# A change to a kernel

A Trainium2 kernel in Tile for eight cores. Each change is traced through the code before it is run; then its result is given, and at the end why.

## The inputs

From the reference program:

~~~python
D_MODEL = 1024
BATCH = 1
SEQ = 1024
DEPTH = 1
GRID_W = 64
MEM_LEN = 256
BRANCH_W = D_MODEL // 2
N_BRANCH = 3
DN_HEADS = 4
DN_HEAD_DIM = BRANCH_W // DN_HEADS
DN_CHUNK = 64
CONV_W = 5
CONV_PAD = CONV_W // 2
ATT_HEADS = 8
ATT_KV_HEADS = 2
ATT_GROUP = ATT_HEADS // ATT_KV_HEADS
ATT_HEAD_DIM = BRANCH_W // ATT_HEADS
ROPE_AXIS_DIM = ATT_HEAD_DIM // 2
ROPE_PAIRS = ROPE_AXIS_DIM // 2
ROPE_THETA = 10000.0
Q_BLOCK = 128
X_HEADS = 4
X_HEAD_DIM = BRANCH_W // X_HEADS
D_FF = 4 * D_MODEL
EPS = 1e-6
DN_QKV_COLS = 3 * BRANCH_W
DN_Z_COLS = BRANCH_W
DN_BETA_COLS = 2 * DN_HEADS
DN_ALPHA_COLS = 2 * DN_HEADS
ATT_Q_COLS = ATT_HEADS * ATT_HEAD_DIM
ATT_KV_COLS = ATT_KV_HEADS * ATT_HEAD_DIM
X_Q_COLS = X_HEADS * X_HEAD_DIM
GATE_COLS = N_BRANCH * D_MODEL
IN_SPLITS = (DN_QKV_COLS, DN_Z_COLS, DN_BETA_COLS, DN_ALPHA_COLS, ATT_Q_COLS, ATT_KV_COLS, ATT_KV_COLS, X_Q_COLS, GATE_COLS)
IN_COLS = sum(IN_SPLITS)
~~~

## The kernel

This version passes the check below. Parts that the changes do not touch are left out, as marked.

~~~python
import numpy as np
import ml_dtypes
import concourse.bass as bass
from concourse import mybir
from concourse.libnrt import PhysicalAddress, get_dma_mask_from_physical, logical_to_physical_core_id
F32 = mybir.dt.float32
BF = mybir.dt.bfloat16
ACT = mybir.ActivationFunctionType
ALU = mybir.AluOpType
AX = mybir.AxisListType
GROUPS = [list(range(8))]
EPS = 1e-6
def input_shard_spec():
    return {}
def _tables():
    bf = ml_dtypes.bfloat16
    p = np.arange(128)
    eye = np.eye(128, dtype=np.float32)
    rev = eye[::-1].copy()
    le = (p[:, None] <= p[None, :]).astype(np.float32)
    gt = (p[:, None] > p[None, :]).astype(np.float32)
    ones = np.ones((128, 128), np.float32)
# ... lines 23 to 29 left out
    cb = np.concatenate([eye, rev, ones, le, gt, np.tile(neg, (1, 4))] + masks, axis=1).astype(bf)
# ... lines 31 to 38 left out
        ss = np.stack([s, -s], 2).reshape(1024, 64)
# ... lines 40 to 46 left out
def blk(j):
    return slice(j * 128, (j + 1) * 128)
def flat(ap):
    return ap.rearrange("p a b -> p (a b)")
def tri(ap, a):
    return ap.rearrange("p (a b) -> p a b", a=a)
def kernel(tc, ins, outs):
# ... lines 54 to 57 left out
    pid = nc.partition_id()
# ... lines 59 to 61 left out
    def pool(name, side, **kw):
        with tc.using_default_side(side):
            cm = tc.sbuf_pool(name=name, **kw)
            return cm, cm.__enter__()
    cst_cm, cst = pool("cst", left, bufs=1)
    wst_cm, wst = pool("wst", left, bufs=5)
    p1b_cm, p1b = pool("p1b", right, bufs=1)
    p1a_cm, p1a = pool("p1a", left, bufs=1)
    ps_cm = tc.psum_pool(name="ps", bufs=1)
    ps = ps_cm.__enter__()
    def PM(nm, dt=F32):
        return ps.tile([128, 512 if dt == F32 else 1024], dt, tag="mm", bufs=4, name=nm)
    def PF(nm, dt=F32):
        return ps.tile([128, 512 if dt == F32 else 1024], dt, tag="fl", bufs=4, name=nm)
    mm = nc.tensor.matmul
    tp = nc.tensor.transpose
    tt = nc.vector.tensor_tensor
    stt = nc.vector.scalar_tensor_tensor
    ts = nc.vector.tensor_scalar
    act = nc.scalar.activation
    gtt = nc.gpsimd.tensor_tensor
    def row8(ap):
        return ap.unsqueeze(1).to_broadcast([128, 8, 128])
    def col(ap, n=8, m=128):
        return ap.unsqueeze(2).to_broadcast([128, n, m])
    one1 = cst.tile([1, 2], F32, name="one1")
    nc.vector.memset(one1[:], 1.0)
    act(one1[:, 1:2], one1[:, 0:1], ACT.Sqrt)
    perm = cst.tile([128, 128], BF, name="perm")
    nc.sync.dma_start(out=perm[:], in_=perm_d[bass.ds(dr, 1), :, :].rearrange("o p f -> p (o f)"))
    cb = cst.tile([128, 2048], BF, name="cb")
    ident, revI, ones_b = cb[:, 0:128], cb[:, 128:256], cb[:, 256:384]
    ULb, UGb = cb[:, 384:512], cb[:, 512:640]
    neg4 = cb[:, 640:1152]
    def lmask(l):
        return cb[:, 1152 + 128 * l:1280 + 128 * l]
    wqkv = [p1a.tile([128, 8, 128], BF, name="wqkv%d" % i) for i in range(3)]
    pc = p1a.tile([128, 3, 516], BF, name="pc")
    diag = p1a.tile([128, 3, 5, 128], BF, name="diag")
    xT = p1a.tile([128, 8, 1024], BF, name="xT")
    R = p1a.tile([128, 514], F32, name="R")
    wxq = p1a.tile([128, 8, 128], BF, name="wxq")
    qr = p1a.tile([128, 16, 64], BF, name="qr")
    rows = p1a.tile([39, 128], BF, name="rows")
# ... lines 106 to 109 left out
    scb = cst.tile([128, 2], BF, name="scb")
    scal = cst.tile([128, 4], F32, name="scal")
    nc.scalar.dma_start(out=scb[:, 0:1], in_=ins["dn_a_log"][0, bass.ds(dr, 1), bass.ds(hd, 1)].to_broadcast([128, 1]))
    nc.scalar.dma_start(out=scb[:, 1:2], in_=ins["dn_dt_bias"][0, bass.ds(dr, 1), bass.ds(hd, 1)].to_broadcast([128, 1]))
    nc.scalar.dma_start(out=scal[:, 0:1], in_=flag_d[bass.ds(dr, 1), :].to_broadcast([128, 1]))
    qkw = cst.tile([128, 2, 64], F32, name="qkw")
    nc.gpsimd.dma_start(out=qkw[:, 0], in_=ins["q_norm_w"][0:1, :].to_broadcast([128, 64]))
    nc.gpsimd.dma_start(out=qkw[:, 1], in_=ins["k_norm_w"][0:1, :].to_broadcast([128, 64]))
    def wcols(c0, n):
        return w_in[0, :, bass.ds(c0, n)].rearrange("(k p) c -> p k c", p=128)
    xts = []
    xbig = [wst.tile([128, 4, 1024], BF, tag="w", name="xt") for _ in range(2)]
    for j in range(8):
        t = xbig[j // 4][:, j % 4]
        nc.sync.dma_start(out=t, in_=x[0, bass.ds((j + dr * (7 - 2 * j)) * 128, 128), :])
        xts.append(t)
        if j == 1:
            nc.sync.dma_start(out=cb[:, 0:384], in_=cb_d[:, 0:384])
        if j == 4:
            nc.sync.dma_start(out=wqkv[1][:], in_=wcols(hd * 128 + 512, 128))
    watt = p1a.tile([128, 8, 194], BF, name="watt")
    nc.sync.dma_start(out=watt[:, :, 0:64], in_=wcols(pid * 64 + 2064, 64))
    nc.sync.dma_start(out=watt[:, :, 64:128], in_=wcols((pid // 4) * 64 + 2576, 64))
    nc.sync.dma_start(out=watt[:, :, 128:192], in_=wcols((pid // 4) * 64 + 2704, 64))
    nc.sync.dma_start(out=watt[:, :, 192:193], in_=wcols(dr * 4 + hd + 2048, 1), allow_slow_non_contiguous=True)
    nc.sync.dma_start(out=watt[:, :, 193:194], in_=wcols(dr * 4 + hd + 2056, 1), allow_slow_non_contiguous=True)
    cf = cst.tile([128, 512], F32, name="cf")
    nc.sync.dma_start(out=cf[:], in_=cf_d[:, :])
    U_le, U_gt, ones_f, ident_f = [cf[:, blk(i)] for i in range(4)]
    nc.sync.dma_start(out=cb[:, 384:2048], in_=cb_d[:, 384:2048])
    rope = p1a.tile([128, 2, 8, 64], F32, name="rope")
    xown = cst.tile([128, 1024], BF, name="xown")
    mts = [p1b.tile([128, 1024], BF, tag="memt", bufs=2, name="memt") for _ in range(2)]
    wkv = p1b.tile([128, 8, 256], BF, name="wkv")
    xsel = cst.tile([128, 256], BF, name="xsel")
    dnw = cst.tile([128, 128], BF, name="dnw")
    fnw = cst.tile([128, 1024], BF, name="fnw")
    def late_loads(tok):
        def ld(dst, src, c):
            nc.gpsimd.tensor_copy(c, tok)
            nc.sync.dma_start(out=dst, in_=src)
        ld(rope[:].rearrange("p a b c -> p (a b c)"), rope_d[bass.ds(dr, 1), :, :].rearrange("o p f -> p (o f)"), rope[0:1, 0, 0, 0:1])
        ld(wqkv[0][:], wcols(hd * 128, 128), wqkv[0][0:1, 0, 0:1])
        ld(wqkv[2][:], wcols(hd * 128 + 1024, 128), wqkv[2][0:1, 0, 0:1])
        ld(xown[:], x[0, bass.ds(pid * 128, 128), :], xown[0:1, 0:1])
        ld(wxq[:], wcols(hd * 128 + 2832, 128), wxq[0:1, 0, 0:1])
        for j in range(2):
            ld(mts[j][:], mem[0, j * 128:(j + 1) * 128, :], mts[j][0:1, 0:1])
        for a in range(2):
            ld(wkv[:, :, blk(a)], ins["w_mem_kv"][0, :, bass.ds(hd * 128 + 512 * a, 128)].rearrange("(k p) c -> p k c", p=128), wkv[0:1, 0, 128 * a:128 * a + 1])
        ld(xsel[:], xsel_d[bass.ds(pid // 4, 1), :, :].rearrange("o p f -> p (o f)"), xsel[0:1, 0:1])
        ld(dnw[:], ins["dn_norm_w"][0:1, :].to_broadcast([128, 128]), dnw[0:1, 0:1])
        ld(fnw[:], ins["final_norm_w"][:].unsqueeze(0).to_broadcast([128, 1024]), fnw[0:1, 0:1])
    gch = []
    def load_gate(after=None):
        c = len(gch)
        t = wst.tile([128, 8, 512], BF, tag="w", bufs=5, name="wg")
        c0 = 1536 if c == 0 else 3344 + 512 * (c - 1)
        if after is not None:
            nc.gpsimd.tensor_copy(t[0:1, 0, 0:1], after)
        nc.sync.dma_start(out=t[:], in_=w_in[0, :, c0:c0 + 512].rearrange("(k p) c -> p k c", p=128))
        gch.append(t)
    wbr, wo = {}, []
    def load_br(n, pl, bufs):
        t = pl.tile([128, 4, 1024], BF, tag="w", bufs=bufs, name="wb")
        src = ins["w_branch"][0, n]
        if n == 1:
            for m, h in enumerate((0, 1, 4, 5)):
                nc.sync.dma_start(out=t[0:64, m], in_=src[h * 64:h * 64 + 64, :])
                nc.sync.dma_start(out=t[64:128, m], in_=src[h * 64 + 128:h * 64 + 192, :])
        else:
            nc.sync.dma_start(out=t[:], in_=src.rearrange("(k p) c -> p k c", p=128))
        wbr[n] = t
    wup, wdn = [], []
    def load_up(pl, bufs):
        c = len(wup)
        t = pl.tile([128, 8, 512], BF, tag="w", bufs=bufs, name="wup")
        return wup.append(t), t, ins["w_up"][0, :, c * 512:(c + 1) * 512].rearrange("(k p) c -> p k c", p=128)
    def load_dn(pl, bufs):
        c = len(wdn)
        t = pl.tile([128, 4, 1024], BF, tag="w", bufs=bufs, name="wdn")
        return wdn.append(t), t, ins["w_down"][0, c * 512:(c + 1) * 512, :].rearrange("(k p) c -> p k c", p=128)
    def load(f, pl, bufs, after=None):
        _, t, src = f(pl, bufs)
        if after is not None:
            nc.scalar.copy(t[0:1, 0, 0:1], after)
        nc.sync.dma_start(out=t[:], in_=src)
    Ya = cst.tile([128, 8, 192], BF, name="Ya")
    Yo = cst.tile([128, 8, 128], BF, name="Yo")
    Ra = cst.tile([128, 8, 192], BF, name="Ra")
    Ro = cst.tile([128, 8, 128], BF, name="Ro")
    gT = cst.tile([128, 3, 8, 128], BF, name="gT")
    zs = cst.tile([128, 4, 128], BF, name="zs")
    xoT = cst.tile([128, 8, 128], BF, name="xoT")
    wvec = cst.tile([128, 39], F32, name="wvec")
    wmix, wmem, wffn = wvec[:, 0:8], wvec[:, 8:16], wvec[:, 16:24]
    nhalf = cst.tile([128, 16], F32, name="nhalf")
    nc.gpsimd.memset(nhalf[:], -0.5)
    epsc = cst.tile([128, 1], F32, name="epsc")
    nc.gpsimd.memset(epsc[:], EPS)
    nc.gpsimd.memset(pc[:, :, 0:2], 0.0)
    def rsq(o, i, n, scale):
        nc.gpsimd.tensor_scalar(o, i, scale, EPS, ALU.mult, ALU.add)
        gtt(o, o, nhalf[:, 0:n], ALU.pow)
    sm = cst.tile([128, 12, 8], F32, name="sm")
    sp, g, nal, bet, bk2, kbs, vbs = [sm[:, i] for i in range(7)]
    nc.vector.tensor_copy(scal[:, 1:3], scb[:])
    ss = cst.tile([128, 16], F32, name="ss")
    rs = cst.tile([128, 16], F32, name="rs")
    def sumsq(t, c, on_act):
        jk = p1a.tile([128, 1024], BF, tag="junk", bufs=1, name="junk")
        if on_act:
            act(jk[:], t, ACT.Square, accum_out=ss[:, c:c + 1])
        else:
            nc.vector.tensor_tensor_reduce(jk[:], t, t, 1.0, 0.0, ALU.mult, ALU.add, ss[:, c:c + 1])
    def xpose(h):
        for d2 in range(4):
            pt = PM("ptx", BF)
            for dd in range(2):
                d = d2 * 2 + dd
                for j in range(4):
                    tp(pt[:, dd * 512 + j * 128:dd * 512 + j * 128 + 128], xts[4 * h + j][:, blk(d)], perm[:])
            if h == 0 and d2 == 0:
                pw = PF("prow", BF)
                tp(pw[:, 0:39], rows[:], ident[0:39, 0:39])
                nc.vector.tensor_copy(wvec[:], pw[:, 0:39])
            for dd in range(2):
                d = d2 * 2 + dd
                o = xT[:, d, h * 512:(h + 1) * 512]
                i = pt[:, dd * 512:dd * 512 + 512]
                if dd and d2 in (1, 3):
                    act(o, i, ACT.Copy, scale=wmix[:, d:d + 1])
                else:
                    ts(o, i, wmix[:, d:d + 1], None, ALU.mult)
# ... lines 244 to 249 left out
    dgr = p1a.tile([128, 2, 5, 128], BF, tag="f4", bufs=5, name="dgr")
    rhi = cst.tile([128, 2, 8], BF, name="rhi")
# ... lines 252 to 255 left out
    xh = p1a.tile([128, 8, 2], BF, name="xh")
# ... lines 257 to 260 left out
    cv = p1b.tile([128, 3, 512], BF, name="cv")
    kR = p1b.tile([128, 512], BF, name="kR")
    qvR = p1b.tile([128, 2, 512], BF, name="qvR")
    kS = p1b.tile([128, 512], BF, name="kS")
    qvS = p1b.tile([128, 2, 512], BF, name="qvS")
    qT, kT, vT = (cv[:, 0], qvR[:, 0]), (cv[:, 1], kR[:]), (cv[:, 2], qvR[:, 1])
    def bk(t, j):
        return t[j // 4][:, blk(j % 4)]
    def pair_send(dst, src, nm):
        with tc.collective(replica_groups=GROUPS, shared_outs=[dst], sems=1, stream=nm) as cc:
            (recv,) = cc.sems
            for arm in tc.SwitchCoreId([mybir.EngineType.Pool], n=128):
                rank = arm.logical % 8
                peer = logical_to_physical_core_id(arm.logical - rank + (rank ^ 1), arm.node_id_4, trn_type="TRN2")
                to = PhysicalAddress.from_phys(peer)
                mask = get_dma_mask_from_physical(int(arm) % 128, peer)
                cc.remote_dma(dst, src, remote_sem=recv, pid=to.pnc, routing_id=to.rid, dma_engine_mask=mask)
            cc.wait_inc(recv, 16, acquire=[dst])
    def qkv_proj(i):
        pp = PF("ppq") if i == 2 else PM("ppq")
        for k in range(8):
            mm(pp[:], wqkv[i][:, k], xT[:, k, 0:512], start=k == 0, stop=k == 7)
        ph = PF("pph")
        for k in range(8):
            mm(ph[:, 0:2], wqkv[i][:, k], xh[:, k], start=k == 0, stop=k == 7)
        return pp, ph
    def qkv_fin(i, t):
        pp, ph = t
        tt(pc[:, i, 2:514], pp[:], R[:, 0:512], ALU.mult)
        tt(pc[:, i, 514:516], ph[:, 0:2], R[:, 512:514], ALU.mult)
    def conv(i, snd):
        pp = PM("ppc") if i == 1 else PF("ppc")
        for t in range(5):
            mm(pp[:], diag[:, i, t], pc[:, i, t:t + 512], start=t == 0, stop=t == 4)
        act(snd[:, ::-1], pp[:], ACT.Silu)
        act(cv[:, i], pp[:], ACT.Silu)
    kp = qkv_proj(1)
    xpose(1)
    weff = cst.tile([128, 3, 5], F32, name="weff")
    wdf = cst.tile([128, 3, 5], F32, name="wdf")
    cw3 = tri(wvec[:, 24:39], 3)
    tt(wdf[:], cw3[:, :, ::-1], cw3, ALU.subtract)
    stt(flat(weff[:]), flat(wdf[:]), scal[:, 0:1], wvec[:, 24:39], ALU.mult, ALU.add)
    for i in (1, 0, 2):
        for t in range(5):
            nc.gpsimd.tensor_scalar(diag[:, i, t], ident, weff[:, i, t:t + 1], 1.0, ALU.mult, ALU.mult)
    pp = PF("prr")
    for e in range(2):
        mm(pp[:, 0:512], ones_b, flat(dgr[:, e, 0:4]), start=e == 0, stop=e == 1)
    nc.vector.tensor_copy(R[:, 0:512], pp[:, 0:512])
    pp = PF("prr")
    for e in range(2):
        mm(pp[:, 0:2], ones_b, dgr[:, e, 4, 0:2], start=e == 0, stop=e == 1)
    nc.vector.tensor_copy(R[:, 512:514], pp[:, 0:2])
    qkv_fin(1, kp)
    conv(1, kS)
    pair_send(kR[:], kS[:], "k")
    for j in range(5, 8):
        sumsq(xts[j], j, True)
    rsq(rs[:, 5:8], ss[:, 5:8], 3, 1.0 / 1024)
    late_loads(kR[0:1, 0:1])
    for _ in range(2):
        load_gate(kR[0:1, 0:1])
    act(nal[:, 0:1], scal[:, 1:2], ACT.Exp)
    permf = p1a.tile([128, 128], F32, name="permf")
    nc.vector.tensor_copy(permf[:], perm[:])
    pp = PF("prl")
    mm(pp[:, 0:8], permf[:], rs[:, 0:8], start=True, stop=True)
    rsl = cst.tile([128, 8], F32, name="rsl")
    nc.vector.tensor_copy(rsl[:], pp[:, 0:8])
    pa = p1a.tile([128, 8, 192], F32, name="pa")
    ab = cst.tile([128, 8, 2], F32, name="ab")
    pas = []
    def pa_copy(j2):
        for jj in range(2):
            j = j2 * 2 + jj
            act(pa[:, j, :], pas[j2][:, jj * 256:jj * 256 + 192], ACT.Copy, scale=rsl[:, j:j + 1])
    for j2 in range(4):
        pp = PM("ppa")
        for jj in range(2):
            j = j2 * 2 + jj
            for k in range(8):
                mm(pp[:, jj * 256:jj * 256 + 194], xT[:, k, blk(j)], watt[:, k, :], start=k == 0, stop=k == 7)
        tt(ab[:, 2 * j2:2 * j2 + 2], tri(pp[:], 2)[:, :, 192:194], col(rsl[:, 2 * j2:2 * j2 + 2], 2, 2), ALU.mult)
        pas.append(pp)
        if j2 < 2:
            pa_copy(j2)
    act(sp, ab[:, :, 1], ACT.Softplus, bias=scal[:, 2:3])
    ts(g, sp, nal[:, 0:1], -1.0, ALU.mult, ALU.mult)
    gU = p1a.tile([128, 2, 8, 128], BF, tag="f4", bufs=5, name="gU")
    ghi = cst.tile([128, 2, 8], BF, name="ghi")
    nc.vector.tensor_copy(ghi[:, 0], g)
    tt(ghi[:, 1], g, ghi[:, 0], ALU.subtract)
    for h in range(2):
        for e in range(2):
            gi = tt(gU[:, e, 4 * h:4 * h + 4], ULb.unsqueeze(1).to_broadcast([128, 4, 128]), col(ghi[:, e, 4 * h:4 * h + 4], 4), ALU.mult)
    pg = PF("pg")
    mm(pg[:, 0:8], U_le, g, start=True, stop=True)
    mm(pg[:, 8:16], U_gt, g, start=True, stop=True)
    mm(pg[:, 16:24], ones_f, g, start=True, stop=True)
    DT = p1b.tile([128, 8, 128], BF, name="DT")
    D = p1a.tile([128, 8, 128], BF, name="D")
    eg = cst.tile([128, 24], F32, name="eg")
    act(eg[:], pg[:, 0:24], ACT.Exp)
    act(bet, ab[:, :, 0], ACT.Tanh, scale=0.5)
    ts(bet, bet, 0.5, 0.5, ALU.mult, ALU.add)
    for h in range(2):
        pp = PM("pD")
        for j in range(4):
            for e in range(2):
                mm(pp[:, blk(j)], gU[:, e, 4 * h + j], UGb, start=e == 0, stop=False)
            mm(pp[:, blk(j)], neg4[:, 0:128], ident, start=False, stop=True)
        dex = act(flat(D[:, 4 * h:4 * h + 4]), pp[:], ACT.Exp)
    with tc.issue_after(dex.ins):
        for j2 in (2, 3):
            pa_copy(j2)
    for h in range(2):
        pp = PF("pdt")
        for e in range(2):
            mm(pp[:], UGb, flat(gU[:, e, 4 * h:4 * h + 4]), start=e == 0, stop=False)
        mm(pp[:], ident, neg4, start=False, stop=True)
        act(flat(DT[:, 4 * h:4 * h + 4]), pp[:], ACT.Exp)
    for i in (0, 2):
        qkv_fin(i, qkv_proj(i))
    conv(0, qvS[:, 0])
    conv(2, qvS[:, 1])
    pair_send(qvR[:], qvS[:], "qv")
    load_gate(qvR[0:1, 0, 0:1])
    for _ in range(4):
        load_gate()
    for n in (0, 1):
        load_br(n, wst, 5)
    f4 = lambda nm: p1a.tile([128, 8, 2, 64], F32, tag="f4", bufs=5, name=nm)
    cwc, cws, qks, qn = f4("cwc"), f4("cws"), f4("qks"), f4("qn")
    for a, c in enumerate((cwc, cws)):
        for b in range(2):
            gtt(c[:, :, b], rope[:, a], qkw[:, b].unsqueeze(1).to_broadcast([128, 8, 64]), ALU.mult)
    qk = pa[:, :, 0:128].rearrange("p a (b c) -> p a b c", b=2)
    act(qks[:], qk, ACT.Square)
    ssq = cst.tile([128, 16], F32, name="ssq")
    nc.vector.tensor_reduce(ssq[:], qks[:].rearrange("p a b c -> p (a b) c"), AX.X, ALU.add)
    rsq(ssq[:], ssq[:], 16, 1.0 / 64)
    vaug = p1b.tile([128, 8, 65], BF, name="vaug")
    nc.gpsimd.tensor_copy(vaug[:, :, 0:64], pa[:, :, 128:192])
    nc.gpsimd.memset(vaug[:, :, 64:65], 1.0)
    ksq = p1a.tile([128, 2, 512], BF, tag="sq", bufs=2, name="ksq")
    nn = cst.tile([128, 16], F32, name="nn")
    kth = cst.tile([128, 16], F32, name="kth")
    kq = cst.tile([128, 8], F32, name="kq")
    GD = p1a.tile([128, 8, 128], BF, name="GD")
    L = p1b.tile([128, 8, 128], BF, name="L")
    LTm = [p1a.tile([128, 8, 128], BF, tag="sq", bufs=2, name="Lm0")]
    T = p1b.tile([128, 8, 128], BF, name="T")
    TT = p1b.tile([128, 8, 128], BF, name="TT")
    for h in range(2):
        sl = slice(4 * h, 4 * h + 4)
        tt(ksq[:, h], kT[h], kT[h], ALU.mult)
        pn = PF("pn")
        for j in range(4):
            mm(pn[:, j:j + 1], ksq[:, h, blk(j)], ones_b[:, 0:1], start=True, stop=True)
        pl = PM("plt")
        for j in range(4):
            mm(pl[:, blk(j)], kT[h][:, blk(j)], kT[h][:, blk(j)], start=True, stop=True)
        tt(flat(GD[:, sl]), pl[:], flat(D[:, sl]), ALU.mult)
        ts(nn[:, sl], pn[:, 0:4], EPS, None, ALU.add)
        nc.vector.reciprocal(kq[:, sl], nn[:, sl])
        tt(bk2[:, sl], bet[:, sl], kq[:, sl], ALU.mult)
        tt(kbs[:, sl], bk2[:, sl], eg[:, sl], ALU.mult)
        li = tt(L[:, sl], GD[:, sl], col(bk2[:, sl], 4), ALU.mult)
        tt(LTm[0][:, sl], L[:, sl], lmask(0).unsqueeze(1).to_broadcast([128, 4, 128]), ALU.mult)
        tt(T[:, sl], ident.unsqueeze(1).to_broadcast([128, 4, 128]), LTm[0][:, sl], ALU.subtract)
        pt = PM("ptt", BF)
        for j in range(4):
            tp(pt[:, blk(j)], T[:, 4 * h + j], ident)
        nc.scalar.copy(flat(TT[:, sl]), pt[:, 0:512])
    gtt(kth[:, 0:8], nn[:, 0:8], nhalf[:, 0:8], ALU.pow)
    gtt(vbs, bet, kth[:, 0:8], ALU.mult)
    nP2 = [p1b.tile([128, 8, 128], BF, tag="nP", bufs=3, name="nP") for _ in range(3)]
    def halves(t, h, b):
        v = flat(t[:, 4 * h:4 * h + 4]).rearrange("p (m t b) -> p t m b", t=2, b=b)
        return v[:, 0], v[:, 1]
    def pview(ap, b):
        return ap.rearrange("p (m b) -> p m b", b=b)
    def zero_half(l):
        for h in range(2):
            nc.gpsimd.memset(halves(nP2[l % 3], h, 1 << l)[0], 0.0)
    for l in range(1, 4):
        zero_half(l)
    for l in range(1, 7):
        m = p1b.tile([128, 8, 128], BF, tag="ltm", bufs=6, name="LTm")
        if l < 4:
            for h in range(2):
                tt(m[:, 4 * h:4 * h + 4], L[:, 4 * h:4 * h + 4], lmask(l).unsqueeze(1).to_broadcast([128, 4, 128]), ALU.mult)
        else:
            for h in range(2):
                gtt(m[:, 4 * h:4 * h + 4], L[:, 4 * h:4 * h + 4], lmask(l).unsqueeze(1).to_broadcast([128, 4, 128]), ALU.mult)
        LTm.append(m)
    def odd(ap, b, w):
        return ap.rearrange("p (m t b) -> p t m b", t=2, b=b)[:, w]
    for l in range(1, 7):
        b = 1 << l
        nP = nP2[l % 3]
        for h in range(2):
            pp = PM("pinv")
            for j in range(4):
                mm(pp[:, j * 64:j * 64 + 64], LTm[l][:, 4 * h + j], odd(TT[:, 4 * h + j], b, 1), start=True, stop=True)
            nc.scalar.mul(halves(nP, h, b)[1], pview(pp[:, 0:256], b), -1.0)
        for h in range(2):
            if l < 6:
                p3 = PM("pinv3")
                for j in range(4):
                    mm(p3[:, j * 64:j * 64 + 64], T[:, 4 * h + j], odd(nP[:, 4 * h + j], b, 1), start=True, stop=True)
                e = halves(TT, h, b)[1]
                p4 = PM("pinv2")
                for j in range(4):
                    mm(p4[:, j * 64:j * 64 + 64], nP[:, 4 * h + j], odd(T[:, 4 * h + j], b, 0), start=True, stop=True)
                tt(e, pview(p3[:, 0:256], b), e, ALU.add)
                e = halves(T, h, b)[0]
                tt(e, pview(p4[:, 0:256], b), e, ALU.add)
            else:
                p3 = PM("pinv3")
                for j in range(4):
                    mm(p3[:, j * 64:j * 64 + 64], T[:, 4 * h + j], odd(nP[:, 4 * h + j], b, 1), start=True, stop=True)
                e = halves(TT, h, b)[1]
                tt(e, pview(p3[:, 0:256], b), e, ALU.add)
        if l < 4:
            zero_half(l + 3)
    for b in range(2):
      with tc.issue_after(gi.ins):
        tt(qn[:, :, b], pa[:, :, b * 64:b * 64 + 64], tri(ssq[:], 8)[:, :, b].unsqueeze(2).to_broadcast([128, 8, 64]), ALU.mult)
    mg4 = "p a b c -> p (a b c)"
    gtt(qks[:].rearrange(mg4), qn[:].rearrange(mg4), cwc[:].rearrange(mg4), ALU.mult)
    gtt(qn[:].rearrange(mg4), qn[:].rearrange(mg4), cws[:].rearrange(mg4), ALU.mult)
    xqT = p1b.tile([128, 512], BF, name="xqT")
    pp = PF("pxq")
    for k in range(8):
        mm(pp[:], wxq[:, k], xT[:, k, 0:512], start=k == 0, stop=k == 7)
    with tc.issue_after(li.ins):
        tt(xqT[:], pp[:], R[:, 0:512], ALU.mult)
    hx = "p a b (x h c) -> p (a b x) h c"
    o5 = qr[:].rearrange("p a (x h c) -> p (a x) h c", x=2, h=2)
    t5 = qks[:].rearrange(hx, x=2, h=2)
    s5 = qn[:].rearrange(hx, x=2, h=2)
    with tc.issue_after(li.ins):
        for hh in range(2):
            tt(o5[:, :, hh], t5[:, :, hh], s5[:, :, 1 - hh], ALU.add)
    qsq = p1a.tile([128, 1024], BF, tag="sq", bufs=2, name="qsq")
    for h in range(2):
        tt(qsq[:, h * 512:(h + 1) * 512], qT[h], qT[h], ALU.mult)
    pq = PM("pnq")
    for j in range(8):
        mm(pq[:, j:j + 1], qsq[:, blk(j)], ones_b[:, 0:1], start=True, stop=True)
    ts(nn[:, 8:16], pq[:, 0:8], EPS, 128.0, ALU.add, ALU.mult)
    gtt(kth[:, 8:16], nn[:, 8:16], nhalf[:, 8:16], ALU.pow)
    with tc.issue_after(dex.ins):
        sumsq(xown[:], 10, True)
        for j in range(2):
            sumsq(mts[j][:], 8 + j, True)
    with tc.issue_after(li.ins):
        rsq(rs[:, 8:11], ss[:, 8:11], 3, 1.0 / 1024)
    xo = p1a.tile([128, 1024], BF, tag="junk", bufs=1, name="xo")
    hTo = cst.tile([128, 8, 128], BF, tag="acc", bufs=1, name="hTo")
    act(xo[:], xown[:], ACT.Copy, scale=rs[:, 10:11])
    pt = PF("pto", BF)
    for d in range(8):
        tp(pt[:, blk(d)], xo[:, blk(d)], ident)
    with tc.issue_after(li.ins):
        tt(hTo[:], tri(pt[:], 8), col(wmix), ALU.mult)
    aqT = p1b.tile([65, 1024], BF, name="aqT")
    akT = p1b.tile([65, 1024], BF, name="akT")
    nc.gpsimd.memset(akT[64:65, :], 1.0)
    for b, dst in ((0, aqT), (1, akT)):
        pt = PF("pta", BF)
        for j in range(8):
            tp(pt[0:64, blk(j)], qr[:, 2 * j + b], ident)
        nc.scalar.copy(dst[0:64, :], pt[0:64, :])
    p1a_cm.__exit__(None, None, None)
    wup_cm, wupp = pool("wup", left, bufs=3, reuse_waits="tile")
    load_br(2, wupp, 3)
    for c in range(2):
        t = wupp.tile([128, 4, 1024], BF, tag="w", bufs=3, name="wo")
        nc.sync.dma_start(out=t[:], in_=ins["w_out"][0, c * 512:(c + 1) * 512, :].rearrange("(k p) c -> p k c", p=128))
        wo.append(t)
    p1d_cm, p1d = pool("p1d", right, bufs=1, reuse_waits="tile")
    p1c_cm, p1c = pool("p1c", right, bufs=1, reuse_waits="tile")
    def T2(nm, dt=BF, shape=(128, 8, 128)):
        return p1c.tile(list(shape), dt, tag="b2", bufs=2, name=nm)
    def T4(nm, dt=BF, shape=(128, 8, 256)):
        return p1c.tile(list(shape), dt, tag="b4", bufs=5, name=nm)
    ATK, vk, qI = T4("ATK"), T4("vk"), T4("qI")
    def own_units():
        for c in range(7):
            pp = PF("pgt")
            if c == 0:
                for k in range(8):
                    mm(pp[:], hTo[:, k], gch[c][:, k], start=k == 0, stop=k == 7)
                zt = cst.tile([128, 512], BF, tag="zt", bufs=1, name="zt")
                act(zt[:], pp[:], ACT.Tanh, scale=0.5)
                ts(zt[:], zt[:], 1.0, 0.5, ALU.add, ALU.mult)
                tt(zt[:], pp[:], zt[:], ALU.mult)
                gtt(zs[:], tri(zt[:], 4), dnw[:].unsqueeze(1).to_broadcast([128, 4, 128]), ALU.mult)
                yield
            else:
                for n in range(4):
                    for k in range(8):
                        mm(pp[:, blk(n)], gch[c][:, k, blk(n)], hTo[:, k], start=k == 0, stop=k == 7)
                    if n == 1:
                        yield
                act(flat(gT[:, (c - 1) // 2, ((c - 1) % 2) * 4:((c - 1) % 2) * 4 + 4]), pp[:], ACT.Tanh, scale=0.5)
                yield
        pt = PF("pto2", BF)
        for d in range(8):
            tp(pt[:, blk(d)], xown[:, blk(d)], ident)
        nc.scalar.copy(flat(xoT[:]), pt[:])
        yield
    mT = p1d.tile([128, 8, 256], BF, name="mT")
    dgm = p1d.tile([128, 2, 128], F32, name="dgm")
    Rm = p1d.tile([128, 256], F32, name="Rm")
    mkT = p1d.tile([128, 256], BF, name="mkT")
    mv = p1d.tile([128, 2, 129], BF, name="mv")
    xm = cst.tile([128, 4], F32, name="xm")
    dxm = p1d.tile([128, 4, 128], BF, name="dxm")
    pxT = p1d.tile([128, 2, 512], BF, name="pxT")
    dv = nc.vector.partition_id() % 2
    def mem_units():
        for j in range(2):
            nc.gpsimd.tensor_scalar(dgm[:, j], ident_f, rs[:, 8 + j:9 + j], 1.0, ALU.mult, ALU.mult)
        nc.gpsimd.memset(mv[:, :, 128:129], 1.0)
        for j in range(2):
            pt = PF("ptm", BF)
            for d in range(8):
                tp(pt[:, blk(d)], mts[j][:, blk(d)], ident)
            tt(mT[:, :, blk(j)], tri(pt[:], 8), col(wmem), ALU.mult)
            yield
        pp = PF("prm")
        mm(pp[:, 0:256], ones_f, flat(dgm[:]), start=True, stop=True)
        nc.scalar.copy(Rm[:], pp[:, 0:256])
        yield
        pp = PF("pmk")
        for k in range(8):
            mm(pp[:, 0:256], wkv[:, k, 0:128], mT[:, k], start=k == 0, stop=k == 7)
        tt(mkT[:], pp[:, 0:256], Rm[:], ALU.mult)
        yield
        pp = PF("pmv")
        for j in range(2):
            for k in range(8):
                mm(pp[:, blk(j)], mT[:, k, blk(j)], wkv[:, k, 128:256], start=k == 0, stop=k == 7)
        for j in range(2):
            act(mv[:, j, 0:128], pp[:, blk(j)], ACT.Copy, scale=rs[:, 8 + j:9 + j])
        yield
        for q in range(2):
            pp = PF("pxs")
            for j in range(2):
                mm(pp[:, j * 256:j * 256 + 256], xqT[:, blk(2 * q + j)], mkT[:], start=True, stop=True)
            nc.vector.tensor_reduce(xm[:, 2 * q:2 * q + 2], tri(pp[:], 2), AX.X, ALU.max)
        for j in range(4):
            nc.gpsimd.tensor_scalar(dxm[:, j], ident, xm[:, j:j + 1], -1.0, ALU.mult, ALU.mult)
        nc.gpsimd.memset(Ya[:, :, 64:192], 0.0)
        yield
        yield
        for m in range(2):
            pp = PF("pxt")
            mm(pp[:], mkT[:, blk(m)], xqT[:], start=True, stop=False)
            mm(pp[:], ones_b, flat(dxm[:]), start=False, stop=True)
            act(pxT[:, m], pp[:], ACT.Exp, scale=128.0 ** -0.5)
        yield
        yield
        for q in range(2):
            po = PF("pxo")
            for j in range(2):
                for m in range(2):
                    mm(po[:, j * 256:j * 256 + 129], pxT[:, m, blk(2 * q + j)], mv[:, m], start=m == 0, stop=m == 1)
            rec = cst.tile([128, 4], F32, tag="rec", bufs=2, name="rec")
            nc.vector.reciprocal(rec[:, 0:2], tri(po[:], 2)[:, :, 128])
            for j in range(2):
                jj = 2 * q + j
                ts(Ya[:, bass.ds(dv * (7 - 2 * jj) + jj, 1), 64:192], po[:, j * 256:j * 256 + 128].unsqueeze(1), rec[:, j:j + 1], None, ALU.mult)
        yield
    mx = cst.tile([128, 8], F32, name="mx")
    mx2 = cst.tile([128, 8, 2], F32, name="mx2")
    dmx = p1d.tile([128, 8, 128], BF, name="dmx")
    def att_units():
# ... lines 643 to 650 left out
        for h in range(2):
# ... lines 652 to 655 left out
            for k2 in range(4):
                pT = p1b.tile([128, 2, 512], BF, tag="ltm", bufs=6, name="pT")
# ... lines 658 to 669 left out
            rec = cst.tile([128, 4], F32, tag="rec", bufs=2, name="rec")
# ... lines 671 to 676 left out
    def fill(*names):
        for n in names:
            next(gens[n], None)
    def drain(n):
        for _ in gens[n]:
            pass
    egd = T2("egd")
    for h in range(2):
        pt = PM("ptk", BF)
        for j in range(4):
            tp(pt[:, blk(j)], kT[h][:, blk(j)], ident)
        sl = slice(4 * h, 4 * h + 4)
# ... lines 689 to 691 left out
        pt = PM("ptv", BF)
# ... lines 693 to 696 left out
        pp = PM("pat")
# ... lines 698 to 701 left out
        pp = PM("pre")
# ... lines 703 to 706 left out
    S = T2("S")
    def do_uw(j2):
        pp = PM("puw")
        for jj in range(2):
            j = 2 * j2 + jj
            mm(pp[:, jj * 256:jj * 256 + 256], TT[:, j], vk[:, j], start=True, stop=True)
        nc.scalar.copy(flat(uw[:, 2 * j2:2 * j2 + 2]), pp[:])
    def do_qm(j2):
        pp = PM("pqm")
        for jj in range(2):
            j = 2 * j2 + jj
            mm(pp[:, jj * 256:jj * 256 + 256], uw[:, j, 128:256], ATK[:, j], start=True, stop=True)
        tt(flat(QM[:, 2 * j2:2 * j2 + 2]), flat(qI[:, 2 * j2:2 * j2 + 2]), pp[:], ALU.subtract)
    def scan(j):
        if j < 7:
            pp = PM("psc")
            mm(pp[:, 0:128], ATK[:, j, 128:256], uw[:, j, 0:128], start=True, stop=j == 0)
            if j:
                mm(pp[:, 0:128], QM[:, j, 128:256], S[:, j], start=False, stop=True)
            nc.scalar.copy(S[:, j + 1], pp[:, 0:128])
        po = PM("po")
        mm(po[:, 0:128], ATK[:, j, 0:128], uw[:, j, 0:128], start=True, stop=j == 0)
        if j:
            mm(po[:, 0:128], QM[:, j, 0:128], S[:, j], start=False, stop=True)
        ts(Yo[:, bass.ds(dv * (7 - 2 * j) + j, 1), :], po[:, 0:128].unsqueeze(1), kth[:, 8 + j:9 + j], None, ALU.mult)
# ... lines 732 to 751 left out
    sq0 = cst.tile([128, 1], F32, name="sq0")
# ... lines 753 to 759 left out
    osq = p1d.tile([128, 128], F32, name="osq")
    so = cst.tile([128, 8], F32, name="so")
    for h in range(4):
        act(osq[:], pdn[:, blk(h)], ACT.Square, accum_out=so[:, h:h + 1])
    yz = p1d.tile([128, 4, 128], F32, name="yz")
    tt(flat(yz[:]), pdn[:], flat(zs[:]), ALU.mult)
    rsq(so[:, 4:8], so[:, 0:4], 4, 1.0 / 128)
    yd = p1d.tile([128, 4, 128], BF, name="yd")
# ... lines 768 to 778 left out
    pt = PM("ptd", BF)
    for h in range(4):
        tp(pt[:, blk(h)], yd[:, h], ident)
    ydT = cst.tile([128, 4, 128], BF, tag="zt", bufs=1, name="ydT")
    nc.scalar.copy(flat(ydT[:]), pt[:, 0:512])
    acc = cst.tile([128, 1024], F32, tag="acc", bufs=1, name="acc")
    def branch(n, yT, last=None):
        for h in range(2):
            pp = PM("pbr")
            for d in range(4):
                for k in range(4):
                    mm(pp[:, blk(d)], wbr[n][:, k, blk(4 * h + d)], yT[:, k], start=k == 0, stop=k == 3)
            last(h, flat(gT[:, n, 4 * h:4 * h + 4]), pp)
    def first(h, gt, pp):
        stt(acc[:, h * 512:(h + 1) * 512], gt, 1.0, pp[:], ALU.add, ALU.mult)
# ... lines 794 to 797 left out
    pp = PM("pyt")
# ... lines 799 to 801 left out
    yaT = p2.tile([128, 4, 128], BF, name="yaT")
# ... lines 803 to 815 left out
    pp = PM("pyx")
# ... lines 817 to 819 left out
    yxT = p2.tile([128, 4, 128], BF, name="yxT")
    nc.vector.tensor_copy(flat(yxT[:]), pp[:])
    mgT = p2.tile([128, 8, 128], BF, name="mgT")
    def tmp():
        return p2.tile([128, 512], F32, tag="tmp", bufs=3, name="tmp")
    def second(h, gt, pp):
        cs = slice(h * 512, (h + 1) * 512)
        t = tmp()
        stt(t[:], gt, 1.0, pp[:], ALU.add, ALU.mult)
        tt(acc[:, cs], t[:], acc[:, cs], ALU.add)
    def third(h, gt, pp):
        t = tmp()
        stt(t[:], gt, 1.0, pp[:], ALU.add, ALU.mult)
        tt(flat(mgT[:, 4 * h:4 * h + 4]), t[:], acc[:, h * 512:(h + 1) * 512], ALU.add)
    branch(1, yaT, second)
    branch(2, yxT, third)
    x2T = p2.tile([128, 8, 128], F32, name="x2T")
    hfT = p2.tile([128, 8, 128], BF, name="hfT")
    x2h = p2.tile([128, 8, 128], BF, name="x2h")
    x2l = p2.tile([128, 8, 128], BF, name="x2l")
    x2s = p2.tile([128, 8, 128], BF, name="x2s")
    for h in range(2):
        sl = slice(4 * h, 4 * h + 4)
# ... lines 843 to 852 left out
    hid = p2.tile([128, 32, 128], BF, name="hid")
    x2 = p2.tile([128, 1024], F32, name="x2")
    s2 = p2.tile([128, 10], F32, name="s2")
    for c in range(8):
        pp = PM("pup")
# ... lines 858 to 860 left out
        rl = p2.tile([128, 512], F32, tag="tmp", bufs=3, name="rl")
# ... lines 862 to 878 left out
    x3 = p2.tile([128, 1024], F32, name="x3")
    yo = p2.tile([128, 1024], BF, name="yo")
    j3 = p2.tile([128, 512], BF, name="j3")
    evr = p2.tile([128, 8, 1], F32, name="evr")
    r3 = p2.tile([128, 2], F32, name="r3")
    parts = []
    for n, (a, b) in enumerate(cuts):
# ... lines 886 to 891 left out
        e = wu2.tile([128, 8, b - a], BF, tag="w", bufs=3, name="ev%d" % n)
# ... lines 893 to 905 left out
    of = out[0].rearrange("(r p) f -> p r f", p=128)
    fin = [wst.tile([128, 4, 1024], BF, tag="w", name="fin") for _ in range(2)]
# ... lines 908 to 922 left out
~~~

## The check

Each version is built for the chip and then run in the instruction-level simulator with its race detector on. The run must end, and the outputs must be finite and agree with the reference within bounds. A version can fail by a data race, a semaphore race, a deadlock, NaN or inf, wrong values, a read of memory that it has not written, or a refusal by the build. The simulator fills memory that was never written with NaN and refuses most reads of bytes that still belong to an earlier tile. Tile gives a tile its slot at its first write; tiles of one tag take their slots in the order in which the code first writes them, while other ready work may be reordered; a deadlock over slots is found when the kernel is built.

## Change 1, to the kernel above

~~~diff
--- before.py
+++ after.py
@@ -139,6 +139,7 @@
     nc.sync.dma_start(out=cb[:, 384:2048], in_=cb_d[:, 384:2048])
     rope = p1a.tile([128, 2, 8, 64], F32, name="rope")
     xown = cst.tile([128, 1024], BF, name="xown")
+    nc.sync.dma_start(out=xown[:], in_=x[0, bass.ds(pid * 128, 128), :])
     mts = [p1b.tile([128, 1024], BF, tag="memt", bufs=2, name="memt") for _ in range(2)]
     wkv = p1b.tile([128, 8, 256], BF, name="wkv")
     xsel = cst.tile([128, 256], BF, name="xsel")
@@ -151,7 +152,6 @@
         ld(rope[:].rearrange("p a b c -> p (a b c)"), rope_d[bass.ds(dr, 1), :, :].rearrange("o p f -> p (o f)"), rope[0:1, 0, 0, 0:1])
         ld(wqkv[0][:], wcols(hd * 128, 128), wqkv[0][0:1, 0, 0:1])
         ld(wqkv[2][:], wcols(hd * 128 + 1024, 128), wqkv[2][0:1, 0, 0:1])
-        ld(xown[:], x[0, bass.ds(pid * 128, 128), :], xown[0:1, 0:1])
         ld(wxq[:], wcols(hd * 128 + 2832, 128), wxq[0:1, 0, 0:1])
         for j in range(2):
             ld(mts[j][:], mem[0, j * 128:(j + 1) * 128, :], mts[j][0:1, 0:1])
@@ -166,9 +166,10 @@
         t = wst.tile([128, 8, 512], BF, tag="w", bufs=5, name="wg")
         c0 = 1536 if c == 0 else 3344 + 512 * (c - 1)
         if after is not None:
-            nc.gpsimd.tensor_copy(t[0:1, 0, 0:1], after)
+            gw = nc.gpsimd.tensor_copy(t[0:1, 0, 0:1], after)
         nc.sync.dma_start(out=t[:], in_=w_in[0, :, c0:c0 + 512].rearrange("(k p) c -> p k c", p=128))
         gch.append(t)
+        return gw if after is not None else None
     wbr, wo = {}, []
     def load_br(n, pl, bufs):
         t = pl.tile([128, 4, 1024], BF, tag="w", bufs=bufs, name="wb")
@@ -291,9 +292,9 @@
     def conv(i, snd):
         pp = PM("ppc") if i == 1 else PF("ppc")
         for t in range(5):
-            mm(pp[:], diag[:, i, t], pc[:, i, t:t + 512], start=t == 0, stop=t == 4)
+            ci = mm(pp[:], diag[:, i, t], pc[:, i, t:t + 512], start=t == 0, stop=t == 4)
         act(snd[:, ::-1], pp[:], ACT.Silu)
-        act(cv[:, i], pp[:], ACT.Silu)
+        return ci, act(cv[:, i], pp[:], ACT.Silu)
     kp = qkv_proj(1)
     xpose(1)
     weff = cst.tile([128, 3, 5], F32, name="weff")
@@ -313,19 +314,21 @@
         mm(pp[:, 0:2], ones_b, dgr[:, e, 4, 0:2], start=e == 0, stop=e == 1)
     nc.vector.tensor_copy(R[:, 512:514], pp[:, 0:2])
     qkv_fin(1, kp)
-    conv(1, kS)
+    ki, ka = conv(1, kS)
     pair_send(kR[:], kS[:], "k")
     for j in range(5, 8):
         sumsq(xts[j], j, True)
     rsq(rs[:, 5:8], ss[:, 5:8], 3, 1.0 / 1024)
+    sumsq(xown[:], 8, False)
     late_loads(kR[0:1, 0:1])
+    rsq(rs[:, 8:9], ss[:, 8:9], 1, 1.0 / 1024)
     for _ in range(2):
         load_gate(kR[0:1, 0:1])
-    act(nal[:, 0:1], scal[:, 1:2], ACT.Exp)
     permf = p1a.tile([128, 128], F32, name="permf")
     nc.vector.tensor_copy(permf[:], perm[:])
     pp = PF("prl")
-    mm(pp[:, 0:8], permf[:], rs[:, 0:8], start=True, stop=True)
+    with tc.issue_after(ki.ins):
+        mm(pp[:, 0:8], permf[:], rs[:, 0:8], start=True, stop=True)
     rsl = cst.tile([128, 8], F32, name="rsl")
     nc.vector.tensor_copy(rsl[:], pp[:, 0:8])
     pa = p1a.tile([128, 8, 192], F32, name="pa")
@@ -343,9 +346,25 @@
                 mm(pp[:, jj * 256:jj * 256 + 194], xT[:, k, blk(j)], watt[:, k, :], start=k == 0, stop=k == 7)
         tt(ab[:, 2 * j2:2 * j2 + 2], tri(pp[:], 2)[:, :, 192:194], col(rsl[:, 2 * j2:2 * j2 + 2], 2, 2), ALU.mult)
         pas.append(pp)
-        if j2 < 2:
+        if j2 < 3:
             pa_copy(j2)
-    act(sp, ab[:, :, 1], ACT.Softplus, bias=scal[:, 2:3])
+    ksq = p1a.tile([128, 2, 512], BF, tag="sq", bufs=2, name="ksq")
+    pls, pns = [], []
+    for h in range(2):
+        tt(ksq[:, h], kT[h], kT[h], ALU.mult)
+        if h == 0:
+            pn2 = PF("pn")
+        pn = pn2[:, 4 * h:4 * h + 4]
+        for j in range(4):
+            mm(pn[:, j:j + 1], ksq[:, h, blk(j)], ones_b[:, 0:1], start=True, stop=True)
+        pl = PM("plt")
+        for j in range(4):
+            pli = mm(pl[:, blk(j)], kT[h][:, blk(j)], kT[h][:, blk(j)], start=True, stop=True)
+        pls.append(pl)
+        pns.append(pn)
+    spi = act(sp, ab[:, :, 1], ACT.Softplus, bias=scal[:, 2:3])
+    with tc.issue_after(spi.ins):
+        act(nal[:, 0:1], scal[:, 1:2], ACT.Exp)
     ts(g, sp, nal[:, 0:1], -1.0, ALU.mult, ALU.mult)
     gU = p1a.tile([128, 2, 8, 128], BF, tag="f4", bufs=5, name="gU")
     ghi = cst.tile([128, 2, 8], BF, name="ghi")
@@ -365,27 +384,61 @@
     act(bet, ab[:, :, 0], ACT.Tanh, scale=0.5)
     ts(bet, bet, 0.5, 0.5, ALU.mult, ALU.add)
     for h in range(2):
-        pp = PM("pD")
+        pp = PF("pD") if h else PM("pD")
         for j in range(4):
             for e in range(2):
                 mm(pp[:, blk(j)], gU[:, e, 4 * h + j], UGb, start=e == 0, stop=False)
             mm(pp[:, blk(j)], neg4[:, 0:128], ident, start=False, stop=True)
         dex = act(flat(D[:, 4 * h:4 * h + 4]), pp[:], ACT.Exp)
     with tc.issue_after(dex.ins):
-        for j2 in (2, 3):
-            pa_copy(j2)
+        pa_copy(3)
+    xo = p1a.tile([128, 1024], BF, tag="junk", bufs=1, name="xo")
+    hTo = cst.tile([128, 8, 128], BF, tag="acc", bufs=1, name="hTo")
+    ts(xo[:], xown[:], rs[:, 8:9], None, ALU.mult)
+    pt = PF("pto", BF)
+    for d in range(8):
+        tp(pt[:, blk(d)], xo[:, blk(d)], ident)
+    with tc.issue_after(gi.ins):
+        tt(hTo[:], tri(pt[:], 8), col(wmix), ALU.mult)
     for h in range(2):
         pp = PF("pdt")
         for e in range(2):
             mm(pp[:], UGb, flat(gU[:, e, 4 * h:4 * h + 4]), start=e == 0, stop=False)
         mm(pp[:], ident, neg4, start=False, stop=True)
         act(flat(DT[:, 4 * h:4 * h + 4]), pp[:], ACT.Exp)
-    for i in (0, 2):
-        qkv_fin(i, qkv_proj(i))
+    nn = cst.tile([128, 16], F32, name="nn")
+    kth = cst.tile([128, 16], F32, name="kth")
+    kq = cst.tile([128, 8], F32, name="kq")
+    GD = p1a.tile([128, 8, 128], BF, name="GD")
+    L = p1b.tile([128, 8, 128], BF, name="L")
+    LTm = [p1a.tile([128, 8, 128], BF, tag="sq", bufs=2, name="Lm0")]
+    T = p1b.tile([128, 8, 128], BF, name="T")
+    TT = p1b.tile([128, 8, 128], BF, name="TT")
+    for h in range(2):
+        sl = slice(4 * h, 4 * h + 4)
+        pn, pl = pns[h], pls[h]
+        tt(flat(GD[:, sl]), pl[:], flat(D[:, sl]), ALU.mult)
+        ts(nn[:, sl], pn[:, 0:4], EPS, None, ALU.add)
+        nc.vector.reciprocal(kq[:, sl], nn[:, sl])
+        tt(bk2[:, sl], bet[:, sl], kq[:, sl], ALU.mult)
+        tt(kbs[:, sl], bk2[:, sl], eg[:, sl], ALU.mult)
+        li = tt(L[:, sl], GD[:, sl], col(bk2[:, sl], 4), ALU.mult)
+        tt(LTm[0][:, sl], L[:, sl], lmask(0).unsqueeze(1).to_broadcast([128, 4, 128]), ALU.mult)
+        tt(T[:, sl], ident.unsqueeze(1).to_broadcast([128, 4, 128]), LTm[0][:, sl], ALU.subtract)
+        pt = PM("ptt", BF)
+        for j in range(4):
+            tp(pt[:, blk(j)], T[:, 4 * h + j], ident)
+        nc.scalar.copy(flat(TT[:, sl]), pt[:, 0:512])
+    gtt(kth[:, 0:8], nn[:, 0:8], nhalf[:, 0:8], ALU.pow)
+    gtt(vbs, bet, kth[:, 0:8], ALU.mult)
+    with tc.issue_after(pli.ins):
+        qps = [qkv_proj(i) for i in (0, 2)]
+    for i, q in zip((0, 2), qps):
+        qkv_fin(i, q)
     conv(0, qvS[:, 0])
     conv(2, qvS[:, 1])
     pair_send(qvR[:], qvS[:], "qv")
-    load_gate(qvR[0:1, 0, 0:1])
+    gwi = load_gate(qvR[0:1, 0, 0:1])
     for _ in range(4):
         load_gate()
     for n in (0, 1):
@@ -403,38 +456,6 @@
     vaug = p1b.tile([128, 8, 65], BF, name="vaug")
     nc.gpsimd.tensor_copy(vaug[:, :, 0:64], pa[:, :, 128:192])
     nc.gpsimd.memset(vaug[:, :, 64:65], 1.0)
-    ksq = p1a.tile([128, 2, 512], BF, tag="sq", bufs=2, name="ksq")
-    nn = cst.tile([128, 16], F32, name="nn")
-    kth = cst.tile([128, 16], F32, name="kth")
-    kq = cst.tile([128, 8], F32, name="kq")
-    GD = p1a.tile([128, 8, 128], BF, name="GD")
-    L = p1b.tile([128, 8, 128], BF, name="L")
-    LTm = [p1a.tile([128, 8, 128], BF, tag="sq", bufs=2, name="Lm0")]
-    T = p1b.tile([128, 8, 128], BF, name="T")
-    TT = p1b.tile([128, 8, 128], BF, name="TT")
-    for h in range(2):
-        sl = slice(4 * h, 4 * h + 4)
-        tt(ksq[:, h], kT[h], kT[h], ALU.mult)
-        pn = PF("pn")
-        for j in range(4):
-            mm(pn[:, j:j + 1], ksq[:, h, blk(j)], ones_b[:, 0:1], start=True, stop=True)
-        pl = PM("plt")
-        for j in range(4):
-            mm(pl[:, blk(j)], kT[h][:, blk(j)], kT[h][:, blk(j)], start=True, stop=True)
-        tt(flat(GD[:, sl]), pl[:], flat(D[:, sl]), ALU.mult)
-        ts(nn[:, sl], pn[:, 0:4], EPS, None, ALU.add)
-        nc.vector.reciprocal(kq[:, sl], nn[:, sl])
-        tt(bk2[:, sl], bet[:, sl], kq[:, sl], ALU.mult)
-        tt(kbs[:, sl], bk2[:, sl], eg[:, sl], ALU.mult)
-        li = tt(L[:, sl], GD[:, sl], col(bk2[:, sl], 4), ALU.mult)
-        tt(LTm[0][:, sl], L[:, sl], lmask(0).unsqueeze(1).to_broadcast([128, 4, 128]), ALU.mult)
-        tt(T[:, sl], ident.unsqueeze(1).to_broadcast([128, 4, 128]), LTm[0][:, sl], ALU.subtract)
-        pt = PM("ptt", BF)
-        for j in range(4):
-            tp(pt[:, blk(j)], T[:, 4 * h + j], ident)
-        nc.scalar.copy(flat(TT[:, sl]), pt[:, 0:512])
-    gtt(kth[:, 0:8], nn[:, 0:8], nhalf[:, 0:8], ALU.pow)
-    gtt(vbs, bet, kth[:, 0:8], ALU.mult)
     nP2 = [p1b.tile([128, 8, 128], BF, tag="nP", bufs=3, name="nP") for _ in range(3)]
     def halves(t, h, b):
         v = flat(t[:, 4 * h:4 * h + 4]).rearrange("p (m t b) -> p t m b", t=2, b=b)
@@ -448,7 +469,7 @@
         zero_half(l)
     for l in range(1, 7):
         m = p1b.tile([128, 8, 128], BF, tag="ltm", bufs=6, name="LTm")
-        if l < 4:
+        if l < 5:
             for h in range(2):
                 tt(m[:, 4 * h:4 * h + 4], L[:, 4 * h:4 * h + 4], lmask(l).unsqueeze(1).to_broadcast([128, 4, 128]), ALU.mult)
         else:
@@ -476,7 +497,7 @@
                     mm(p4[:, j * 64:j * 64 + 64], nP[:, 4 * h + j], odd(T[:, 4 * h + j], b, 0), start=True, stop=True)
                 tt(e, pview(p3[:, 0:256], b), e, ALU.add)
                 e = halves(T, h, b)[0]
-                tt(e, pview(p4[:, 0:256], b), e, ALU.add)
+                lv = tt(e, pview(p4[:, 0:256], b), e, ALU.add)
             else:
                 p3 = PM("pinv3")
                 for j in range(4):
@@ -489,8 +510,10 @@
       with tc.issue_after(gi.ins):
         tt(qn[:, :, b], pa[:, :, b * 64:b * 64 + 64], tri(ssq[:], 8)[:, :, b].unsqueeze(2).to_broadcast([128, 8, 64]), ALU.mult)
     mg4 = "p a b c -> p (a b c)"
-    gtt(qks[:].rearrange(mg4), qn[:].rearrange(mg4), cwc[:].rearrange(mg4), ALU.mult)
-    gtt(qn[:].rearrange(mg4), qn[:].rearrange(mg4), cws[:].rearrange(mg4), ALU.mult)
+    with tc.issue_after(gwi.ins):
+        gtt(qks[:].rearrange(mg4), qn[:].rearrange(mg4), cwc[:].rearrange(mg4), ALU.mult)
+    with tc.issue_after(li.ins):
+        tt(qn[:].rearrange(mg4), qn[:].rearrange(mg4), cws[:].rearrange(mg4), ALU.mult)
     xqT = p1b.tile([128, 512], BF, name="xqT")
     pp = PF("pxq")
     for k in range(8):
@@ -505,7 +528,8 @@
         for hh in range(2):
             tt(o5[:, :, hh], t5[:, :, hh], s5[:, :, 1 - hh], ALU.add)
     qsq = p1a.tile([128, 1024], BF, tag="sq", bufs=2, name="qsq")
-    for h in range(2):
+    with tc.issue_after(lv.ins):
+      for h in range(2):
         tt(qsq[:, h * 512:(h + 1) * 512], qT[h], qT[h], ALU.mult)
     pq = PM("pnq")
     for j in range(8):
@@ -513,19 +537,9 @@
     ts(nn[:, 8:16], pq[:, 0:8], EPS, 128.0, ALU.add, ALU.mult)
     gtt(kth[:, 8:16], nn[:, 8:16], nhalf[:, 8:16], ALU.pow)
     with tc.issue_after(dex.ins):
-        sumsq(xown[:], 10, True)
         for j in range(2):
-            sumsq(mts[j][:], 8 + j, True)
-    with tc.issue_after(li.ins):
-        rsq(rs[:, 8:11], ss[:, 8:11], 3, 1.0 / 1024)
-    xo = p1a.tile([128, 1024], BF, tag="junk", bufs=1, name="xo")
-    hTo = cst.tile([128, 8, 128], BF, tag="acc", bufs=1, name="hTo")
-    act(xo[:], xown[:], ACT.Copy, scale=rs[:, 10:11])
-    pt = PF("pto", BF)
-    for d in range(8):
-        tp(pt[:, blk(d)], xo[:, blk(d)], ident)
-    with tc.issue_after(li.ins):
-        tt(hTo[:], tri(pt[:], 8), col(wmix), ALU.mult)
+            sumsq(mts[j][:], 9 + j, True)
+    rsq(rs[:, 9:11], ss[:, 9:11], 2, 1.0 / 1024)
     aqT = p1b.tile([65, 1024], BF, name="aqT")
     akT = p1b.tile([65, 1024], BF, name="akT")
     nc.gpsimd.memset(akT[64:65, :], 1.0)
@@ -584,7 +598,7 @@
     dv = nc.vector.partition_id() % 2
     def mem_units():
         for j in range(2):
-            nc.gpsimd.tensor_scalar(dgm[:, j], ident_f, rs[:, 8 + j:9 + j], 1.0, ALU.mult, ALU.mult)
+            nc.gpsimd.tensor_scalar(dgm[:, j], ident_f, rs[:, 9 + j:10 + j], 1.0, ALU.mult, ALU.mult)
         nc.gpsimd.memset(mv[:, :, 128:129], 1.0)
         for j in range(2):
             pt = PF("ptm", BF)
@@ -606,7 +620,7 @@
             for k in range(8):
                 mm(pp[:, blk(j)], mT[:, k, blk(j)], wkv[:, k, 128:256], start=k == 0, stop=k == 7)
         for j in range(2):
-            act(mv[:, j, 0:128], pp[:, blk(j)], ACT.Copy, scale=rs[:, 8 + j:9 + j])
+            act(mv[:, j, 0:128], pp[:, blk(j)], ACT.Copy, scale=rs[:, 9 + j:10 + j])
         yield
         for q in range(2):
             pp = PF("pxs")
~~~

### Trace

1. The diff, hunk by hunk.
- `xown` is loaded at once by an ungated `nc.sync.dma_start`; its gated `ld` is removed.
- `load_gate` returns the gpsimd token copy `gw`, or None.
- `conv` returns its last matmul and its last activation.
- After the k send: `sumsq(xown[:], 8, False)` (tag junk, `ss` column 8) and `rsq(rs[:, 8:9], ...)`; the `nal` Exp moves; the `prl` matmul gets an edge after `ki`.
- `pa_copy(2)` moves into the loop; `ksq`, `pn2` (tag fl) and two `plt` (tag mm) come forward; `nal` follows `spi`.
- `pD` h=1 goes to tag fl; `xo`/`hTo` come forward; the L/T block comes forward; the two `qkv_proj` calls run before both `qkv_fin`; `gwi` is kept.
- The old L/T block is removed.
- Mask l=4 moves to Vector; `lv` is recorded.
- The `qks` product gets an edge after `gwi`; the `qn` product moves to Vector; `qsq` gets an edge after `lv`.
- The `mts` columns become 9 and 10 in `ss`, `rs`, `dgm` and `mv`.

2. Early `xown`. Who writes it before the first read? `nc.sync.dma_start(out=xown[:], in_=x[0, bass.ds(pid * 128, 128), :])` fills all 128x1024 elements, and `sumsq(xown[:], 8, False)` reads them later in code. The tile is in `cst` with its own name, so no earlier tile owns the bytes. The source expression is the one that the removed `ld` used. Tile supplies the semaphore for the DMA-to-Vector dependency. Closed.

3. Column renumbering. Do any readers keep an old index? Own: `ss[:, 8:9]` -> `rs[:, 8:9]` -> `ts(xo[:], xown[:], rs[:, 8:9], ...)`. Memory j=0,1: `sumsq(mts[j][:], 9 + j, True)` writes 9 and 10, `rsq(rs[:, 9:11], ss[:, 9:11], 2, ...)` covers both, `dgm` reads `9 + j:10 + j`, and `mv` scales with the same. Columns 0 to 7 keep their meaning; the tiles have 16 columns. The printed readers agree.

4. Tag junk, bufs=1. The first-write order is the x squares (j up to 7), `xown`'s junk, `xo`, then two `mts` junks. `xo` waits for the previous junk's accessors. The first `mts` junk waits for `xo`'s readers, the eight `tp(pt[:, blk(d)], xo...)`. Those need `xo` and a slot for `pto`, and neither needs `mts`. `tensor_tensor_reduce` here has SBUF operands starting at partition 0, so no quadrant mismatch arises. No cycle.

5. Tag mm, four slots. Could `ppa3`, held until after `dex`, starve the chain? Order: ppa0..3 take slots 0..3. `pa_copy` 0, 1 and 2 free slots 0, 1 and 2; they need only `rsl`. `plt0` takes 0, `plt1` takes 1, `pD` h=0 takes 2. Held at once: ppa3, plt0, plt1, pD0, exactly four. `pD` h=1 is now `PF`, so `dex` does not need a fifth mm slot. After the h=0 Exp slot 2 is free, and after `dex` `pa_copy(3)` frees slot 3. `ptt0`, `ptt1` and then `ppq` for i=0 follow as these and the `plt` slots free through `GD`. `GD` needs `D`, already produced. No cycle over mm.

6. Tag fl, four slots. Order: prl, pn2, pg, pD1, pto, pdt0, pdt1, pph0, ppq2, pph2, ppc0, ppc2. `pn2` lives until `ts(nn[:, sl], pn[:, 0:4], ...)` of h=1. With pn2, pg, pD1 and pto the count is four (prl freed by `rsl`). pdt0 takes pg's after the `eg` Exp, pdt1 takes pD1's after `dex`. The two projections hold pph0, ppq2 and pph2 together: three, plus at most pn2 makes four. ppc0 comes after `qkv_fin(0, ...)` has freed pph0, and ppc2 after `qkv_fin(2, ...)`. Neither `qkv_fin` needs a further fl slot. `ppq` of i=0 is in mm. Closed.

7. PSUM content of `pn2`. Eight single matmuls write columns 0..7 of one bank, each `start=True, stop=True`. By the Trainium skill's PSUM page, a first matmul clears written-bits over the bank but not data; since none accumulates, the earlier columns stay. Vector reads come after the h=1 writes in code, and two engines on one bank of one tile are serialized. Values: `pn[:, 0:4]` for h is `pn2[:, 4h:4h+4]`, matching `nn[:, sl]`. No fault.

8. The early k block reads `kT[1] = kR[:]`. Is it written? `pair_send(kR[:], kS[:], "k")` has `cc.wait_inc(recv, 16, acquire=[dst])` earlier in code. A cross-core cycle? Each core's send needs `conv(1, kS)` and nothing of the new readers, so both sends can leave before either core waits in `plt` h=1. The qv send now follows `pli` on TensorE, which needs the peer's k, already sent independently. No cycle.

9. The L/T block inputs: `bet` is finished by `ts(bet, bet, 0.5, 0.5, ...)` above; `eg`, `D`, `lmask(0)`, `ident` and `nhalf` have earlier writers. `GD` takes one PSUM input, `pl`. `kth` and `vbs` remain SBUF-only on gpsimd. Names `nn`, `kq`, `L`, `T`, `TT`, `li` exist before their later uses, including `issue_after(li.ins)`. Tag sq: ksq, Lm0, then qsq takes ksq's slot after the `pn` matmuls; `LTm[0]` is not used in the l=1..6 loop. Closed.

10. `nal` order. Exp writes `nal[:, 0:1]` after `spi`, and `ts(g, sp, nal[:, 0:1], ...)` reads it next in code. `scal` 1 and 2 are filled long before. Both are ScalarE, so the edge agrees with code order.

11. Edges. `ki`, `pli`: TensorE, earlier than `prl` and the projections. `gi`: Vector, before `hTo`. `lv`: last set at l=5, h=1; level l=6 takes the other arm, so the name exists; `T` at that point does not depend on `qsq`. `gwi`: its write needs a `wst` slot. Slots: two xt, wg0, wg1, wg2 make five, so it needs no release, only `qvR`. Then `qks` follows. Every edge points forward.

12. Product split. `qks = qn*cwc` on gpsimd reads `qn`; `tt(qn, qn, cws)` on Vector overwrites it. Does anything order them? These touch the same tile on different engines, and Tile tracks the write-after-read. `qks` is no input of the Vector product, and the Vector wait for `qks` leads back to `qvR`, whose send needs nothing from this pair in code order. `o5` reads both later. The f4 tag has dgr, gU, cwc, cws, qks in five slots and qn takes dgr's, unchanged in order. Closed.

13. Remaining. `hTo` (tag acc) precedes `acc`, and both keep their order; `tt(hTo...)` has one PSUM input and an SBUF broadcast. Mask l=4 on Vector uses the l<4 form, all SBUF. No new tile name adds SBUF. `gw` is returned only if set. Left-out lines (`own_units` and `att_units` in part, sums of j<5) are not judged.

14. Weighing. No printed line gives a fault. The riskiest change is the mm pressure with `ppa3` held across `plt0`, `plt1` and `pD0`; it is closed by `pp = PF("pD") if h else PM("pD")` and by `pa_copy(2)` in the loop. The next is the `qn` overwrite, closed by tracked dependencies. The forecast is a pass, with slot scheduling as the residual risk.

Verdict before the run: it passes the check (chance of passing: 82 in 100).

### Result

The version passed the check.

## Why change 1 passed

A near version deadlocked:

~~~text
concourse.bass_interp.DeadlockException: Deadlock detected!
Tile pD_674 (needed by I-675, InstMatmult from kernel.py::388) is waiting for a slot of tag 'mm' of pool 'ps' (bufs=4); all of that tag's slots are held by plt_637, plt_648, ppa_594, ppa_612.
If the tiles on a line above must be live at the same time, raise bufs= for their tag or give some of them another tag.
Core 0, ins I-676, InstMatmult from kernel.py::388 deadlocked waiting for instruction I-675, InstMatmult from kernel.py::388 to start in instruction I-676
Core 0, ins I-677, InstMatmult from kernel.py::389 deadlocked waiting for instruction I-676, InstMatmult from kernel.py::388 to start in instruction I-677
[cut]
~~~

From that version to this one:

~~~diff
--- before.py
+++ after.py
@@ -347,5 +347,5 @@
         tt(ab[:, 2 * j2:2 * j2 + 2], tri(pp[:], 2)[:, :, 192:194], col(rsl[:, 2 * j2:2 * j2 + 2], 2, 2), ALU.mult)
         pas.append(pp)
-        if j2 < 2:
+        if j2 < 3:
             pa_copy(j2)
     ksq = p1a.tile([128, 2, 512], BF, tag="sq", bufs=2, name="ksq")
@@ -353,5 +353,7 @@
     for h in range(2):
         tt(ksq[:, h], kT[h], kT[h], ALU.mult)
-        pn = PF("pn")
+        if h == 0:
+            pn2 = PF("pn")
+        pn = pn2[:, 4 * h:4 * h + 4]
         for j in range(4):
             mm(pn[:, j:j + 1], ksq[:, h, blk(j)], ones_b[:, 0:1], start=True, stop=True)
@@ -383,5 +385,5 @@
     ts(bet, bet, 0.5, 0.5, ALU.mult, ALU.add)
     for h in range(2):
-        pp = PM("pD")
+        pp = PF("pD") if h else PM("pD")
         for j in range(4):
             for e in range(2):
@@ -390,6 +392,5 @@
         dex = act(flat(D[:, 4 * h:4 * h + 4]), pp[:], ACT.Exp)
     with tc.issue_after(dex.ins):
-        for j2 in (2, 3):
-            pa_copy(j2)
+        pa_copy(3)
     xo = p1a.tile([128, 1024], BF, tag="junk", bufs=1, name="xo")
     hTo = cst.tile([128, 8, 128], BF, tag="acc", bufs=1, name="hTo")
~~~

The change brings the two `plt` tiles ahead of `pD`, so the four slots of tag mm are the place where it could most easily break.

In the near version the loop copied only `ppa` 0 and 1 (`if j2 < 2:`). `ppa` 2 and 3 waited for `pa_copy` behind `issue_after(dex.ins)`. Each `plt` is read only by `tt(flat(GD[:, sl]), pl[:], flat(D[:, sl]), ALU.mult)`, which needs `D`, and `D` comes from the Exp of `pD`. The message lists exactly these holders: `plt_637, plt_648, ppa_594, ppa_612`. So `pD` needed a slot that only work after `pD` could free. The message does not say which `pD` half or which `ppa` index; two `ppa` left uncopied makes the first half, and `ppa` 2 and 3, likely.

Here `if j2 < 3:` frees `ppa` 2 with only `rsl` needed, so mm holds `ppa` 3, two `plt` and the first `pD`: four. `pp = PF("pD") if h else PM("pD")` sends the second half to tag fl, where `pn2`, `pg` and that `pD` fit in four slots; the single `pn2` saves one more. Then `dex` runs, `pa_copy(3)` and the `GD` products free mm. The rule, from the message and the code: at least one of a tag's holders must be releasable without the tile that waits.

On a chip. No chip run of this version is shown, and a pass in the simulator leaves that open.

The trace in hindsight. The forecast was right. Step 5 decided it: it counted "ppa3, plt0, plt1, pD0, exactly four" and named the copy of `ppa` 2 and the move of the second `pD`, which the near version lacked. Its inference from `PF` is too strong: in tag mm the second half could have taken the first half's slot after the h=0 Exp, which the same step says frees slot 2. So `if j2 < 3:`, with only `pa_copy(3)` left behind `issue_after(dex.ins)`, removes the deadlock in the message. Step 6 closed the fl side with pn2, pg, pD1 and pto at four. Step 11 holds as well. It says "`gwi`: its write needs a `wst` slot. Slots: two xt, wg0, wg1, wg2 make five, so it needs no release"; that count is right, since two `xbig`, two earlier gates and this one make five, and "only `qvR`" includes the peer's qv send, because a later read of the acquired `qvR` waits for that count. The peer's qv send follows its own `pli` and so needs this core's k, whose send needs `conv(1, kS)` and nothing of the new readers, as step 8 says. The pass settles the doubts over slots, the `qn` overwrite and column renumbering for the simulator. Step 13 leaves parts unseen, and it is wrong to list `own_units` among them: that function is printed whole, and of the two only `att_units` has lines left out.

To carry over. When a change brings tiles of a shared PSUM tag forward, list which tiles hold its slots when each later tile is first written, and check that one of them can be freed without that tile, edges from `issue_after` included.
